# A change to a kernel

A Trainium2 kernel in raw Bass. Each change is traced through the code before it is run; then its result is given, and at the end why.

## The inputs

From the reference program:

~~~python
D_MODEL = 1024
BATCH = 1
SEQ = 512
DEPTH = 1
DEC_BATCH = 8
DEC_SEQ = 4
PAST_LEN = 1024
PAGE_SIZE = 128
MIX_WIDTH = D_MODEL
MLA_HEADS = 8
MLA_V_DIM = 64
MLA_NOPE_DIM = 64
MLA_ROPE_DIM = 32
MLA_Q_LORA = 256
MLA_KV_LORA = 128
MLA_WIDTH = MLA_HEADS * MLA_V_DIM
NSA_HEADS = 8
NSA_KV_HEADS = 2
NSA_HEAD_DIM = 64
NSA_GROUP = NSA_HEADS // NSA_KV_HEADS
NSA_WIDTH = NSA_HEADS * NSA_HEAD_DIM
NSA_KV_WIDTH = 2 * NSA_KV_HEADS * NSA_HEAD_DIM
CMP_BLOCK = 32
CMP_STRIDE = 16
SEL_BLOCK = 64
SEL_TOP_N = 16
WINDOW = 512
Q_BLOCK = 128
ROPE_THETA = 10000.0
RMS_EPS = 1e-6
LN_EPS = 1e-5
NEG_INF = -1e30
MLA_SCALE = (MLA_NOPE_DIM + MLA_ROPE_DIM) ** -0.5
NSA_SCALE = NSA_HEAD_DIM ** -0.5
ALPHA = (2 * DEPTH) ** 0.25
BETA = (8 * DEPTH) ** -0.25
IN_SPLITS = (MLA_Q_LORA, MLA_KV_LORA, MLA_ROPE_DIM, MLA_WIDTH, NSA_WIDTH, NSA_KV_WIDTH, NSA_KV_WIDTH, NSA_KV_WIDTH, 3 * NSA_HEADS, NSA_WIDTH)
kernel_name = 'hymba_mla_nsa_deepnorm_step'
~~~

The reference program's inputs, by name, type and shape:

~~~text
x_prompt: float32 [1, 512, 1024]
x_sample: float32 [8, 4, 1024]
cache_mla: float32 [1, 80, 128, 160]
cache_cmp_kv: float32 [1, 80, 128, 2, 2, 64]
cache_sel_kv: float32 [1, 80, 128, 2, 2, 64]
state_win_kv: float32 [1, 8, 512, 2, 2, 64]
page_table: int32 [8, 8]
w_in: float32 [1, 1024, 2744]
q_norm_g: float32 [1, 256]
w_uq: float32 [1, 256, 768]
kv_norm_g: float32 [1, 128]
w_uk: float32 [1, 128, 512]
w_uv: float32 [1, 128, 512]
cmp_pos_emb: float32 [1, 32, 2, 64]
cmp_w1: float32 [1, 2, 32, 64, 64]
cmp_b1: float32 [1, 2, 64]
cmp_w2: float32 [1, 2, 64, 64]
w_o: float32 [1, 1024, 1024]
ln_g: float32 [1, 1024]
ln_b: float32 [1, 1024]
~~~

## The kernel

This version passes the check below. Parts that the changes do not touch are left out, as marked.

~~~python
import math
from contextlib import ExitStack
import numpy as np
import concourse.bass as bass
from concourse import mybir
from concourse.alu_op_type import AluOpType as ALU
F32 = mybir.dt.float32
I32 = mybir.dt.int32
ACT = mybir.ActivationFunctionType
AX_X = mybir.AxisListType.X
P = 128
D_MODEL = 1024
SEQ = 512
DEC_B, DEC_T = 8, 4
PAST = 1024
PAGE = 128
PAGES = PAST // PAGE
NS_TOK = DEC_B * DEC_T
NTOK = SEQ + NS_TOK
PT = SEQ // P
NT = PT + 1
ST = PT
KC = D_MODEL // P
H = 8
G, HG = 2, 4
HD = 64
NOPE, ROPE, KVL, QL = 64, 32, 128, 256
QH = NOPE + ROPE
ROW = KVL + ROPE
MW = H * HD
KVW = 2 * G * HD
# ... lines 32 to 61 left out
def constants():
# ... lines 63 to 67 left out
    for t in range(NT):
        r = rows(t)
        pos = np.arange(r) + P * t if t < PT else PAST + np.arange(r) % DEC_T
# ... lines 71 to 85 left out
    for g in range(NG):
        s = np.arange(NS_TOK)
        b = GB * g + p // RB
        ok = (s[None, :] // DEC_T == b[:, None]) & (s[None, :] % DEC_T <= tok[:, None])
# ... lines 90 to 98 left out
class Uses:
    def __init__(self, n, bank0, steps, count):
        self.n, self.bank0, self.base, at = n, bank0, {}, 0
        for step in steps:
            if count(*step):
                self.base[step] = at
                at += count(*step)
    def at(self, *step, j=0):
        return self.base[step] + j
def weave(a, b):
    out, done, total = [], [0.0, 0.0], [sum(w for _, w in x) for x in (a, b)]
    at = [0, 0]
# ... lines 111 to 117 left out
KINDS = ("pcmp", "psel", "pwin", "pmla")
UNITS = ([(i, kind, h) for i in range(PT) for kind in KINDS[:3] for h in range(G if kind == "pcmp" else H)]
         + [(i, "pmla", h) for i in range(PT) for h in range(H)])
NU, N_NSA = len(UNITS), len(UNITS) - PT * H
BRANCHES = []
# ... lines 123 to 129 stand in the diff
BANKS_OF = {k: n // 4 for k, n in PAGES_OF.items()}
KEYS_T = {"mla": 4, "sel": 2, "win": 1}
def plan():
# ... lines 133 to 151 left out
    for t in range(NT):
        def chunks(k, half):
# ... lines 154 to 163 left out
    for n, x in enumerate(ITEMS):
# ... lines 165 to 183 left out
        if c:
            a, g = c
            mixed = body[:a]
# ... lines 187 to 208 left out
        i, kind, _ = UNITS[min(m, NU - 1)]
# ... lines 210 to 217 left out
    for m in range(N_NSA, NU + V_LAG):
        steps += slot(m)
        k, h = divmod(m - N_NSA, H)
        if h == 1 and k + 1 < PT:
            steps.append(("qup", k + 1))
        if h == 4 and k + 1 < PT:
            steps.append(("qh", k + 1))
        for n, m0 in OUT_AT.items():
            for d, kind in ((0, "mix"), (1, "out"), (2, "root"), (3, "norm_y")):
                if m - N_NSA == m0 + d:
                    steps.append((kind, n))
    steps += [(kind, NT - 1) for kind in ("mix", "out", "root", "norm_y")]
# ... lines 230 to 237 stand in the diff
def t_uses(kind, *a):
    if kind == "post":
        return 2 if a[0] == B_Q else 1
    if kind == "keys":
# ... lines 242 to 248 stand in the diff
def o_uses(kind, *a):
    return int(kind == "cmpout" or (kind == "pv" and a[0] != "win") or (kind == "pvalue" and spare_bank(*UNITS[a[0]])))
def v_uses(kind, *a):
    return int(kind == "pvalue" and UNITS[a[0]][2] == 0 and not spare_bank(*UNITS[a[0]]))
def build(nc, io):
    STEPS = plan()
# ... lines 255 to 260 stand in the diff
    LOADS = [(("sel", 0, 2), 5, None), (("sel", 0, 3), 6, None), (("sel", 0, 0), 4, ("mla", 0)),
             (("sel", 0, 1), 3, ("mla", 0)), (("win", 0, 0), 2, ("mla", 1)), (("win", 0, 1), 1, ("mla", 1)),
             (("sel", 1, 0), 0, ("mla", 1)), (("sel", 1, 1), 4, ("sel", 0)), (("sel", 1, 2), 3, ("sel", 0)),
# ... lines 264 to 272 left out
    with ExitStack() as ctx:
        def sb(name, parts, cols, dt=F32):
            return ctx.enter_context(nc.sbuf_tensor(name, [parts, cols], dt))
        def sem(name):
            return ctx.enter_context(nc.semaphore(name))
        psum = ctx.enter_context(nc.psum_tensor("psum", [P, 8, 512], F32))
        def bank_of(pool, u):
            return psum[:, pool.bank0 + u % pool.n, :]
# ... lines 281 to 283 left out
        wuk = sb("wuk", P, H * NOPE)
        wuv = sb("wuv", P, H * HD)
        w2 = sb("w2", HD, 2 * HD)
        b1 = sb("b1", HD, 2)
# ... lines 288 to 294 left out
        krT = sb("krT", QH, NTOK)
# ... lines 296 to 315 left out
        zs = zsil[:, :].rearrange("p (t n) -> p t n", t=NT)
# ... lines 317 to 347 left out
        hid = take(512, HD).rearrange("p (k g n) -> p k g n", k=2, g=G)
# ... lines 349 to 370 left out
        KT = take(4096, QH).rearrange("p (h n) -> p h n", h=H)
# ... lines 372 to 375 left out
        acc = bufA[:, 4896 - MW:4896]
        ezr = rtmp[:, :].rearrange("p (s n) -> p s n", s=2)
        otmp = rtmp[:, 512:1024]
# ... lines 379 to 393 left out
        biasv = take(2, HD)
        nmp = take(4 * H).rearrange("p (s h) -> p s h", s=4)
        lp = take(4 * H).rearrange("p (s h) -> p s h", s=4)
        coef = take(H)
# ... lines 398 to 404 stand in the diff
            eng.wait_ge(pool.full[u % pool.n], u // pool.n + 1)
        def wait_copied(eng, pool, u):
            eng.wait_ge(pool.free[u % pool.n], u // pool.n + 1)
        c_land = [sem(f"c_land{i}") for i in range(2)]
        m_land = [sem(f"m_land{i}") for i in range(DEC_B)]
        r_land = [sem(f"r_land{i}") for i in range(7)]
        sel_read = sem("sel_read")
        ident_in, const_in, page_in, wsmall_in, pos_in, wo_in, ln_in = (
            sem(n) for n in ("ident_in", "const_in", "page_in", "wsmall_in", "pos_in", "wo_in", "ln_in"))
        x_in = [sem(f"x_in{i}") for i in range(2)]
        w_in = [sem(f"w_in{i}") for i in range(2)]
        y_in = [sem(f"y_in{i}") for i in range(2)]
        y_out = [sem(f"y_out{i}") for i in range(2)]
        cmp_out, rows_out, win_copy, grow_out, grow_in = (
            sem(n) for n in ("cmp_out", "rows_out", "win_copy", "grow_out", "grow_in"))
        roped = sem("roped")
        sqrt_done = sem("sqrt_done")
        normed = sem("normed")
        z_recip = sem("z_recip")
        z_done = sem("z_done")
        gate_done = sem("gate_done")
        h_shift, h_exp, h_done = sem("h_shift"), sem("h_exp"), sem("h_done")
        q_roped = sem("q_roped")
        bd_ready = sem("bd_ready")
# ... lines 429 to 434 stand in the diff
        y_var, y_sqrt, y_done = sem("y_var"), sem("y_sqrt"), sem("y_done")
        act_own, dve_own, pool_own = sem("act_own"), sem("dve_own"), sem("pool_own")
        def own(eng, s):
            count = [0]
            def f(ins):
                count[0] += 1
                ins.then_inc(s, 1)
                eng.wait_ge(s, count[0])
            return f
        def nchunks(t):
# ... lines 445 to 458 stand in the diff
            return [(j, cuts[j], cuts[j + 1]) for j in range(4)]
        def value_bank(i, kind):
            pool = O if spare_bank(i, kind) else V
            return pool, pool.at("pvalue", UNITS.index((i, kind, 0)))
        def z_of(b, t):
            r = rows(t)
            return (zs[0:r, t, 0:MW], zs[0:r, t, MW:]) if b == B_ZMLA else (zs[0:r, t, MW:], ezr[0:r, (t + 1) % 2])
# ... lines 466 to 478 left out
        def _(sp):
# ... lines 480 to 483 left out
            def load_w(b):
                if b >= 2:
                    wait_full(sp, A, A.at("proj", b - 2, NT - 1))
# ... lines 487 to 490 left out
                return sp.value_load(ptab[0:1, b * PAGES + k:b * PAGES + k + 1], min_val=0,
                                     max_val=io["cache_mla"].shape[1] - 1)
# ... lines 493 to 499 stand in the diff
                        "a b (c s) k g d -> (a b c) (s k g d)", s=CMP_S)).then_inc(c_land[t % 2], 16)
                    return
# ... lines 502 to 520 left out
            sp.dma_start(wuk[:, :], io["w_uk"][0]).then_inc(wsmall_in, 16)
# ... lines 522 to 532 left out
            with nc.allow_non_contiguous_dma(reason="128 values"):
                sp.dma_start(b1[:, :], io["cmp_b1"][0].rearrange("k e -> e k")).then_inc(wsmall_in, 16)
# ... lines 535 to 545 left out
            for t in range(NT):
                wait_copied(sp, A, A.at("proj", B_CMPSEL, t))
# ... lines 548 to 557 left out
            for t in range(NT):
                sp.wait_ge(normed, t + 1)
                sp.wait_ge(roped, t + 1)
                dst = io["p_mla"][0, 0, t * P:(t + 1) * P] if t < PT else io["s_mla"][0].rearrange("b t f -> (b t) f")
                sp.dma_start(dst, row3[0:rows(t), t, :]).then_inc(rows_out, 16)
            sp.wait_ge(gate_done, NT)
            with nc.allow_non_contiguous_dma(reason="768 values"):
                sp.dma_start(gdram.rearrange("b (t h) -> t b h", h=H),
# ... lines 566 to 575 stand in the diff
                r = rows(t)
                dst = (io["p_sel"][0, 0, t * P:(t + 1) * P] if t < PT
                       else io["s_sel"][0].rearrange("b t k g d -> (b t) k g d"))
                sp.dma_start(dst.rearrange("t k g d -> t (k g d)"), kv3[0:r, t, KVW:2 * KVW]).then_inc(rows_out, 16)
                if t < PT:
# ... lines 581 to 586 left out
            for what, k, last in LOADS:
                if last is None:
                    wait_full(sp, A, A.at("proj", B_ZNSA, NT - 1))
                elif last[0] == "sel":
                    sp.wait_ge(sel_read, last[1] + 1)
                else:
                    wait_full(sp, O, O.at("pv", *(("sel", last[1]) if last[0] == "win" else last)))
# ... lines 594 to 602 left out
            wait_full(sp, A, A.at("score", *ITEMS[-1], 0))
            sp.dma_start(lng, io["ln_g"][0].partition_broadcast(P)).then_inc(ln_in, 16)
            sp.dma_start(lnb, io["ln_b"][0].partition_broadcast(P)).then_inc(ln_in, 16)
            wait_full(sp, O, O.at("pv", "sel", NG - 1))
            sp.dma_start(wo, io["w_o"][0].rearrange("(c p) n -> p c n", p=P)).then_inc(wo_in, 16)
            wait_full(sp, T, T.at("onsa"))
# ... lines 609 to 621 left out
            sp.wait_ge(rows_out, 16 * (NT + 2 * PT + 1 + DEC_B))
        @block.tensor
        def _(pe):
            def claim(pool, u):
                if u >= pool.n:
                    pe.wait_ge(pool.free[u % pool.n], u // pool.n)
                return bank_of(pool, u)
            def turn(out, in_):
                return pe.transpose(out, in_, ident[0:in_.shape[0], 0:in_.shape[0]])
            def turn_x(t):
                pe.wait_ge(x_in[t % 2], 16 * (t // 2 + 1))
                r = rows(t)
                for j in range(2):
# ... lines 635 to 639 left out
                    ins.then_inc(T.full[u % T.n], 1)
            def project(b, t):
# ... lines 642 to 657 left out
                ins.then_inc(A.full[u % A.n], 1)
            def post(b, t):
                r = rows(t)
                if b == B_MLA:
# ... lines 662 to 668 left out
                    turn(bank[0:QH, 3 * r:4 * r], row3[0:r, t, ROW - QH:ROW]).then_inc(T.full[u % T.n], 1)
                elif b == B_Q:
                    for v, src in enumerate((qraw, qrot)):
                        if v == 0:
                            wait_copied(pe, A, A.at("proj", b, t))
# ... lines 674 to 679 left out
                        ins.then_inc(T.full[u % T.n], 1)
                else:
                    pe.wait_ge(roped, 3 * NT + t + 1)
                    u = T.at("post", b, t)
                    bank = claim(T, u)
                    turn(bank[:, 0:r], kv3[0:r, t, KVW:KVW + G * HD])
                    turn(bank[:, r:2 * r], kv3[0:r, t, 2 * KVW:2 * KVW + G * HD]).then_inc(T.full[u % T.n], 1)
            def turn_chunks(t, k, half):
                n = nchunks(t)
                if k == 0 and half == 0:
# ... lines 690 to 712 stand in the diff
                bank = claim(O, u)
                wk, wv = w2[:, 0:HD], w2[:, HD:2 * HD]
                for g in range(G):
                    pe.matmul(bank[g * HD:(g + 1) * HD, 0:n], wk, hid[:, 0, g, 0:n], start=True, stop=True)
                for g in range(G):
                    if t < PT:
                        for s in range(2):
                            o = P + (s * G + g) * HD
                            ins = pe.matmul(bank[0:CH, o:o + HD], hid[:, 1, g, s * CH:(s + 1) * CH], wv,
# ... lines 722 to 726 left out
                ins.then_inc(O.full[u % O.n], 1)
            def query_up(first, q, r, half):
# ... lines 729 to 733 left out
                ins.then_inc(S.full[u % S.n], 1)
# ... lines 735 to 740 left out
            def turn_keys(kind, g, b):
# ... lines 742 to 747 left out
                for j in range(KEYS_T[kind]):
# ... lines 749 to 759 left out
                    ins.then_inc(T.full[u % T.n], 1)
            def score(kind, g, b):
# ... lines 762 to 765 left out
                for j in range(BANKS_OF[kind]):
# ... lines 767 to 774 left out
                    if b == GB - 1:
                        ins.then_inc(A.full[u % A.n], 1)
            def score_new(kind, g):
                u = S.at("new", kind, g)
                cols, new = slice(g * P, (g + 1) * P), slice(SEQ, NTOK)
# ... lines 780 to 786 left out
                ins.then_inc(S.full[u % S.n], 1)
# ... lines 788 to 797 left out
            def weigh(kind, g):
# ... lines 799 to 803 left out
                if kind == "mla":
                    new, v = row3[0:NS_TOK, ST, 0:KVL], slice(0, KVL)
                else:
                    col = KVW if kind == "sel" else 2 * KVW
                    new, v = kv3[0:NS_TOK, ST, col + G * HD:col + KVW], slice(G * HD, KVW)
# ... lines 809 to 818 left out
                ins.then_inc(sel_read if kind == "sel" else O.full[u % O.n], 1)
            def scores(n):
# ... lines 821 to 824 left out
                if kind == "pcmp":
                    if h == 0 and i == 0:
                        wait_copied(pe, O, O.at("cmpout", NT - 1))
# ... lines 828 to 830 left out
                elif kind == "pmla":
                    if h == 0:
                        for j in range(2):
                            wait_copied(pe, T, T.at("qh", i, j=j))
                    if h == 0 and i == 0:
                        for j in range(HG):
                            wait_copied(pe, S, S.at("kup", j))
                        pe.wait_ge(key_rows, 2)
                    ins = pe.matmul(bank[:, 0:keys], QT[:, i % 2, h, :], KT[:, h, 0:keys], start=True, stop=True)
                else:
                    if h == 0 and i == 0:
                        pe.wait_ge(pad_ready, 1 + int(kind == "pwin"))
# ... lines 843 to 845 left out
                ins.then_inc(S.full[u % S.n], 1)
            def turn_p(n):
# ... lines 848 to 853 left out
                ins.then_inc(T.full[u % T.n], 1)
            def values(n):
# ... lines 856 to 858 left out
                wait_copied(pe, T, T.at("pturn", n))
# ... lines 860 to 862 left out
                else:
                    if kind == "pmla" and h == 0 and i == 0:
                        for t in range(PT):
                            wait_copied(pe, S, S.at("vup", t))
# ... lines 867 to 874 left out
                if n + 1 == NU or UNITS[n + 1][:2] != (i, kind):
                    ins.then_inc(pool.full[u % pool.n], 1)
            pe.wait_ge(ident_in, 16)
            for step in STEPS:
# ... lines 879 to 885 left out
                elif kind == "pos":
                    pe.wait_ge(const_in, 16)
                    pe.wait_ge(pos_in, 32)
                    u = T.at("pos")
                    bank = claim(T, u)
                    for k in range(2):
                        ins = turn(bank[:, 16 * k:16 * k + 16], peN[:, k * P:(k + 1) * P])
                    ins.then_inc(T.full[u % T.n], 1)
# ... lines 894 to 908 stand in the diff
                    hidden(*a)
                elif kind == "cmpout":
                    compress_out(*a)
                elif kind == "wuk":
                    u = T.at(*step)
                    bank = claim(T, u)
                    for c in range(4):
                        h = 4 * a[0] + c
                        ins = turn(bank[0:NOPE, c * P:(c + 1) * P], wuk[:, h * NOPE:(h + 1) * NOPE])
                    ins.then_inc(T.full[u % T.n], 1)
# ... lines 919 to 921 left out
                elif kind == "qhead":
# ... lines 923 to 927 left out
                    ins.then_inc(T.full[u % T.n], 1)
                elif kind == "qlat":
                    for j in range(2):
                        wait_copied(pe, T, T.at("wuk", j))
                    wait_copied(pe, T, T.at("qhead"))
# ... lines 933 to 937 left out
                    ins.then_inc(S.full[u % S.n], 1)
                elif kind == "keys":
                    turn_keys(*a)
                elif kind == "score":
                    if step == ("score", "mla", 0, 0):
                        wait_copied(pe, S, S.at("qlat"))
# ... lines 944 to 952 left out
                elif kind == "oturn":
                    wait_copied(pe, O, O.at("pv", *a))
                    u = T.at(*step)
                    turn(claim(T, u)[:, 0:P], orow).then_inc(T.full[u % T.n], 1)
                elif kind == "omla":
                    wait_copied(pe, T, T.at("oturn", "mla", NG - 1))
# ... lines 959 to 964 left out
                    ins.then_inc(S.full[u % S.n], 1)
                elif kind == "cscore":
# ... lines 967 to 974 left out
                    ins.then_inc(S.full[u % S.n], 1)
                elif kind == "cturn":
# ... lines 977 to 980 left out
                    turn(bank[0:CH, P:2 * P], Pc[:, CH:2 * CH]).then_inc(T.full[u % T.n], 1)
                elif kind == "imp0":
                    wait_copied(pe, T, T.at("cturn", a[0]))
                    u = S.at(*step)
                    pe.matmul(claim(S, u)[:, 0:SEL_TILES], PcT[:, 0, :], C("imap")[0:CH, :], start=True,
                              stop=True).then_inc(S.full[u % S.n], 1)
                elif kind == "imp1":
                    wait_copied(pe, S, S.at("imp0", a[0]))
                    u = S.at(*step)
                    pe.matmul(claim(S, u)[:, 0:SEL_TILES], C("headsum"), impr, start=True,
                              stop=True).then_inc(S.full[u % S.n], 1)
                elif kind == "onsa":
                    wait_copied(pe, T, T.at("oturn", "sel", NG - 1))
# ... lines 994 to 997 left out
                    ins.then_inc(T.full[u % T.n], 1)
                elif kind == "kup":
                    j = a[0]
                    u = S.at(*step)
                    pe.matmul(claim(S, u), wuk[:, j * P:(j + 1) * P], ckvT[:, 0:SEQ], start=True,
                              stop=True).then_inc(S.full[u % S.n], 1)
                elif kind == "vup":
                    t = a[0]
                    u = S.at(*step)
                    pe.matmul(claim(S, u), ckvT[:, t * P:(t + 1) * P], wuv[:, :], start=True,
                              stop=True).then_inc(S.full[u % S.n], 1)
# ... lines 1009 to 1011 left out
                elif kind == "qh":
                    pe.wait_ge(q_roped, a[0] + 2)
                    for half in range(2):
# ... lines 1015 to 1019 left out
                        ins.then_inc(T.full[u % T.n], 1)
                elif kind == "pscore":
                    scores(*a)
                elif kind == "pturn":
# ... lines 1024 to 1026 left out
                elif kind == "mix":
                    n, t = a[0], ORDER[a[0]]
                    r = rows(t)
                    if n == 0:
                        wait_copied(pe, S, S.at("omla"))
                        wait_copied(pe, T, T.at("onsa"))
                    else:
                        pe.wait_ge(mixed, PT + n)
                    for j in range(2):
                        u = T.at(*step, j=j)
                        bank = claim(T, u)
                        for c in range(4):
                            ins = turn(bank[:, c * r:(c + 1) * r], zs[0:r, t, (4 * j + c) * P:(4 * j + c + 1) * P])
                        ins.then_inc(T.full[u % T.n], 1)
                elif kind == "out":
# ... lines 1042 to 1046 left out
                    if n == 0:
# ... lines 1048 to 1054 left out
                        ins.then_inc(S.full[u % S.n], 1)
                        continue
                    for half in range(2):
# ... lines 1058 to 1062 left out
                        ins.then_inc(S.full[u % S.n], 1)
        @block.scalar
        def _(act):
            ok = own(act, act_own)
            def arrive(pool, u):
                wait_full(act, pool, u)
                return bank_of(pool, u)
            def block_out(b, t):
# ... lines 1071 to 1078 left out
                if b == B_MLA:
# ... lines 1080 to 1084 left out
                    wait_copied(act, A, u)
# ... lines 1086 to 1126 left out
            def query_out(u, r, half):
                act.copy(qm[0:r, half * 4 * QH:(half + 1) * 4 * QH],
                         arrive(S, u)[0:r, 0:4 * QH]).then_inc(S.free[u % S.n], 1)
# ... lines 1130 to 1161 left out
            for step in STEPS:
# ... lines 1163 to 1168 left out
                    block_out(*a)
                elif kind == "chunks":
                    t, k, half = a
# ... lines 1172 to 1184 stand in the diff
                        query_out(S.at(*step) + half, NS_TOK, half)
                elif kind == "qlat":
                    u = S.at("qlat")
# ... lines 1188 to 1202 left out
                elif kind == "pv" and a[0] == "mla":
                    u = O.at(*step)
                    act.copy(orow, arrive(O, u)[:, 0:P]).then_inc(O.free[u % O.n], 1)
# ... lines 1206 to 1208 left out
                elif kind == "kup":
# ... lines 1210 to 1212 left out
                    act.copy(KT[0:NOPE, 2 * j + 1, :], bank[NOPE:P, :]).then_inc(S.free[u % S.n], 1)
# ... lines 1214 to 1216 left out
                elif kind == "qh":
                    u = T.at(*step, j=0)
                    act.copy(QT[:, a[0] % 2, 0:4, :],
                             arrive(T, u)[0:QH, :].rearrange("p (h n) -> p h n", h=4)).then_inc(T.free[u % T.n], 1)
# ... lines 1221 to 1230 left out
                elif kind == "root":
                    n, r = a[0], rows(ORDER[a[0]])
                    act.wait_ge(y_var, n + 1)
                    act.activation(lnr[0:r, n % 2:n % 2 + 1], bnag[0:r, n % 2, 1:2], ACT.Sqrt,
                                   bias=C("eps")[0:r, 1:2]).then_inc(y_sqrt, 1)
        @block.vector
        def _(dve):
            ok = own(dve, dve_own)
            def arrive(pool, u):
                wait_full(dve, pool, u)
                return bank_of(pool, u)
            def four(bank, n):
                return bank[:, 0:4 * n].rearrange("p (c n) -> p c n", c=4)
            def work_on(b, t):
                r = rows(t)
                u = A.at("proj", b, t)
                if b == B_MLA:
# ... lines 1248 to 1254 left out
                    dve.scalar_tensor_tensor(out=a[:, 0:QL], in0=a[:, 0:QL], scalar=rstd[0:r, t, 0:1],
                                             in1=gains[0:r, 0:QL], op0=ALU.mult, op1=ALU.mult).then_inc(normed, 1)
                elif b == B_WINGATE:
                    wait_copied(dve, A, u)
# ... lines 1259 to 1261 left out
            def post_out(b, t):
                r, c0 = rows(t), t * P
                u = T.at("post", b, t)
                if b == B_MLA:
# ... lines 1266 to 1268 left out
                    dve.tensor_copy(krT[NOPE:QH, c0:c0 + r], bank[NOPE:QH, 3 * r:4 * r]).then_inc(T.free[u % T.n], 1)
# ... lines 1270 to 1277 left out
            def compressed(t):
                u = O.at("cmpout", t)
                bank = arrive(O, u)
                if t < PT:
# ... lines 1282 to 1284 left out
                else:
                    ok(dve.memset(vcbd, 0.0))
                    dve.tensor_copy(kcT[:, SEQ:NTOK], bank[:, 0:CHP])
                    for hh in range(HG):
                        s = slice(hh * CHP, (hh + 1) * CHP)
                        ins = dve.tensor_copy(vcbd[s, :, hh * HD:(hh + 1) * HD],
# ... lines 1291 to 1298 stand in the diff
                dve.memset(hid[:, :, :, n - 1:n], 0.0)
                for k in range(2):
# ... lines 1301 to 1307 stand in the diff
                e, h = hez[:, :, :, 0:n], hid[:, :, :, 0:n]
                ok(dve.tensor_scalar(e, e, 1.0, None, ALU.add))
                ok(dve.reciprocal(e, e))
                dve.tensor_tensor(h, h, e, ALU.mult).then_inc(h_done, 1)
            def minimum(pool, u, out, src, mask, scale, least):
                dve.tensor_tensor_reduce(out, src, mask, -scale, CLAMP, ALU.add, ALU.min, least).then_inc(
                    pool.free[u % pool.n], 1)
            def newest(kind, g):
                u, at = S.at("new", kind, g), PAGES_OF[kind] * P
# ... lines 1317 to 1319 left out
            def minima(kind, g):
# ... lines 1321 to 1334 left out
                for j in range(n):
                    wait_copied(dve, A, A.at("score", kind, g, 0) + j)
                wait_copied(dve, S, S.at("new", kind, g))
# ... lines 1338 to 1406 left out
            def branch_out(i, kind):
# ... lines 1408 to 1411 left out
                pool, u = value_bank(i, kind)
                bank = heads(arrive(pool, u))
                ok(dve.tensor_scalar(coef, lp[:, k, :], 1e-30, None, ALU.max))
                ok(dve.reciprocal(coef, coef))
# ... lines 1416 to 1430 stand in the diff
                kind, a = step[0], step[1:]
                if kind == "x":
                    u, r = T.at(*step, j=1), rows(a[0])
                    dve.tensor_copy(xT[:, 4:8, a[0] * P:a[0] * P + r], four(arrive(T, u), r)).then_inc(T.free[u % T.n], 1)
# ... lines 1435 to 1440 left out
                elif kind == "pos":
                    u = T.at("pos")
                    dve.tensor_copy(peT, arrive(T, u)[:, 0:32].rearrange("p (k n) -> p k n", k=2)).then_inc(
# ... lines 1444 to 1452 stand in the diff
                elif kind == "hid" and a[1] == 1:
                    hidden_sum(a[0])
                elif kind == "hsilu":
                    hidden_silu(a[0])
                elif kind == "zrecip":
                    wait_copied(dve, A, A.at("proj", *a))
                    e = z_of(*a)[1]
                    ok(dve.tensor_scalar(e, e, 1.0, None, ALU.add))
# ... lines 1461 to 1463 left out
                elif kind == "wuk":
                    u = T.at(*step)
                    dve.tensor_copy(wukT[:, a[0] * 512:(a[0] + 1) * 512], arrive(T, u)[0:NOPE, :]).then_inc(
# ... lines 1467 to 1487 left out
                elif kind == "pv" and a[0] == "win":
                    u = O.at("pv", "sel", a[1])
                    dve.tensor_copy(orow, arrive(O, u)[:, 0:P]).then_inc(O.free[u % O.n], 1)
                elif kind == "oturn" and a[0] == "sel":
                    nsa_out(a[1])
                elif kind == "omla":
                    u = S.at("omla")
                    zm = zs[0:NS_TOK, ST, 0:MW]
                    dve.tensor_tensor(zm, arrive(S, u)[0:NS_TOK, :], zm, ALU.mult).then_inc(S.free[u % S.n], 1)
                elif kind == "cscore":
# ... lines 1498 to 1500 left out
                    dve.tensor_scalar(cmin, cmin, 1.0, None, ALU.mult).then_inc(cp_min, 1)
                elif kind == "cnorm":
# ... lines 1503 to 1506 left out
                    dve.tensor_scalar(Pc[:, CH:], Pc[:, 0:CH], grow[:, 0, a[0]:a[0] + 1], None, ALU.mult).then_inc(cp_norm, 1)
# ... lines 1508 to 1511 left out
                elif kind in ("imp0", "imp1"):
                    u = S.at(*step)
                    dve.tensor_copy(impr if kind == "imp0" else impm, arrive(S, u)[:, 0:SEL_TILES]).then_inc(
                        S.free[u % S.n], 1)
                elif kind == "drop":
                    wait_copied(dve, S, S.at("imp1", a[0]))
# ... lines 1518 to 1528 left out
                elif kind == "qh":
                    u = T.at(*step, j=1)
                    dve.tensor_copy(QT[:, a[0] % 2, 4:8, :],
                                    arrive(T, u)[0:QH, :].rearrange("p (h n) -> p h n", h=4)).then_inc(T.free[u % T.n], 1)
# ... lines 1533 to 1543 left out
                elif kind == "out":
# ... lines 1545 to 1559 left out
                    for half in range(2 if n else 0):
                        u = S.at(*step, j=half)
                        yh = y[:, half * 512:(half + 1) * 512]
                        dve.scalar_tensor_tensor(out=yh, in0=yh, scalar=ALPHA, in1=arrive(S, u)[0:r, :],
                                                 op0=ALU.mult, op1=ALU.add).then_inc(S.free[u % S.n], 1)
# ... lines 1565 to 1567 left out
                elif kind == "norm_y":
# ... lines 1569 to 1576 left out
                    dve.scalar_tensor_tensor(out=y, in0=y, scalar=root, in1=lnb[0:r], op0=ALU.mult,
                                             op1=ALU.add).then_inc(y_done, 1)
        @block.gpsimd
        def _(pool):
            ok = own(pool, pool_own)
            def rope(out, x, r, n, d, t, table, done, value):
# ... lines 1583 to 1593 left out
                pool.tensor_tensor(out, ta, tb, ALU.add).then_inc(done, 1)
# ... lines 1595 to 1597 left out
            def silu(b, t):
# ... lines 1599 to 1601 left out
                pool.tensor_tensor(z, z, e, ALU.mult).then_inc(z_done, 1)
                pool.wait_ge(z_done, n)
            pool.wait_ge(const_in, 16)
            turns = 0
            for step in STEPS:
                if step[0] == "zrecip" and step[1:] != (B_ZNSA, NT - 1):
# ... lines 1608 to 1614 stand in the diff
                        s = slice(g * HD, (g + 1) * HD)
                        ins = pool.tensor_copy(padK[s, j, g, :], (selKT, winKT)[j][s, 0:SEQ])
                    ins.then_inc(pad_ready, 1)
# ... lines 1618 to 1623 left out
                wait_copied(pool, A, A.at("proj", b, t))
# ... lines 1625 to 1638 left out
            wait_full(pool, A, A.at("proj", B_ZNSA, NT - 1))
            ok(pool.memset(bufA[:, 0:2 * SR], 0.0))
            for dst, src in ((qnbd, qnT3), (qrbd, qrT3)):
                for g in range(G):
                    s = slice(g * HD, (g + 1) * HD)
                    ins = pool.tensor_copy(dst[s].rearrange("p (t h) -> p h t", h=H)[:, g * HG:(g + 1) * HG, :],
                                           src[s, :, SEQ:NTOK])
            ins.then_inc(bd_ready, 1)
            pool.wait_ge(bd_ready, 1)
            for half in range(2):
# ... lines 1649 to 1661 stand in the diff
                    rope_queries(P, step[1], step[1] + 2)
    return nc
    return nc
# ... lines 1665 to 1667 left out
_OUTS = [("y_prompt", (1, SEQ, D_MODEL)), ("y_sample", (DEC_B, DEC_T, D_MODEL)), ("p_mla", (1, 1, SEQ, ROW)),
         ("p_cmp", (1, 1, SEQ, 2, G, HD)), ("p_sel", (1, 1, SEQ, 2, G, HD)), ("p_win", (1, 1, SEQ, 2, G, HD)),
         ("s_mla", (1, DEC_B, DEC_T, ROW)), ("s_cmp", (1, DEC_B, DEC_T, 2, G, HD)),
         ("s_sel", (1, DEC_B, DEC_T, 2, G, HD)), ("s_win", (1, DEC_B, WIN, 2, G, HD))]
# ... lines 1672 to 1688 left out
~~~

## The check

Each version is built for the chip and then run in the instruction-level simulator with its race detector on. The run must end, and the outputs must be finite and agree with the reference within bounds. A version can fail by a data race, a semaphore race, a deadlock, NaN or inf, wrong values, a read of memory that it has not written, or a refusal by the build. The simulator fills memory that was never written with NaN and refuses most reads of bytes that still belong to an earlier tile. The race detector takes semaphore waits and drains, with what follows from them, as order. Queue order serves between TensorE's matmuls and transposes, except in the row-tile case below; on another engine it does not order a compute instruction's write after an earlier compute instruction's read, whatever the distance. It also counts as data races, when nothing orders them, two engines on one PSUM bank and 32-partition quadrant, reads included; two matmuls from different row tiles of one tiling mode into one bank and quadrant; and two Pool instructions in which different Q7 cores both read or both write the same 16 partitions, the cores being counted from each operand's start partition. A wait on an engine's compute instruction covers its earlier compute instructions. Most reads of SBUF or PSUM bytes last written under another tensor's name are refused, padding included.

## Change 1, to the kernel above

~~~diff
--- before.py
+++ after.py
@@ -123,7 +123,7 @@
 for _u in UNITS:
     if _u[:2] not in BRANCHES:
         BRANCHES.append(_u[:2])
-T_LAG, V_LAG = 2, 4
+T_LAG, V_LAG = 3, 5
 ORDER = [ST] + list(range(PT))
 ITEMS = [("mla", 0), ("mla", 1), ("sel", 0), ("win", 0), ("sel", 1), ("win", 1)]
 PAGES_OF = {"mla": PAGES, "sel": PAGES, "win": WIN // PAGE}
@@ -230,8 +230,8 @@
     return steps
 OUT_AT = {0: 12, 1: 18, 2: 24, 3: 30}
 def s_uses(kind, *a):
-    return {"bias": 1, "qup_s": 2, "qlat": 1, "omla": 1, "new": 1, "cscore": 1, "imp0": 1, "imp1": 1, "kup": 1,
-            "vup": 1, "qup": 2, "pscore": 1}.get(kind, 0) + (a[1] == 0 if kind == "hid" else 0) + (
+    return {"qup_s": 2, "qlat": 1, "omla": 1, "new": 1, "cscore": 1, "imp0": 1, "imp1": 1, "kup": 1,
+            "vup": 1, "qup": 2, "pscore": 1}.get(kind, 0) + (
                 1 + (a[0] > 0) if kind == "out" else 0)
 def a_uses(kind, *a):
     return 1 if kind == "proj" else BANKS_OF[a[0]] if kind == "score" and a[2] == 0 else 0
@@ -242,7 +242,7 @@
         return KEYS_T[a[0]]
     if kind == "probs":
         return PAGES_OF[a[0]] // 4 + 1
-    return {"x": 2, "pos": 1, "wuk": 1, "chunks": 2, "qhead": 1, "cturn": 1, "oturn": 1, "onsa": 1, "qh": 2, "pturn": 1,
+    return {"x": 2, "pos": 1, "wuk": 1, "qhead": 1, "cturn": 1, "oturn": 1, "onsa": 1, "qh": 2, "pturn": 1,
             "mix": 2}.get(kind, 0)
 def spare_bank(i, kind, h=0):
     return kind == "pmla" and i % 2 == 1 and h == 0
@@ -255,6 +255,8 @@
     A = Uses(2, 0, STEPS, a_uses)
     S = Uses(2, 2, STEPS, s_uses)
     T = Uses(2, 4, STEPS, t_uses)
+    K = Uses(2, 2, STEPS, lambda kind, *a: 2 if kind == "chunks" else 0)
+    B = Uses(1, 7, STEPS, lambda kind, *a: int(kind == "bias" or (kind == "hid" and a[1] == 0)))
     O = Uses(1, 6, STEPS, o_uses)
     V = Uses(1, 7, STEPS, v_uses)
     SLOT, SLOTS = 2048, 5
@@ -398,7 +400,7 @@
         bnst = take(12).rearrange("p (s n) -> p s n", s=2)
         bnag = take(4).rearrange("p (s n) -> p s n", s=2)
         lnr = take(2)
-        for pool, name in ((A, "a"), (S, "s"), (T, "t"), (O, "o"), (V, "v")):
+        for pool, name in ((A, "a"), (S, "s"), (T, "t"), (O, "o"), (V, "v"), (K, "c"), (B, "b")):
             pool.full = [sem(f"{name}_full{i}") for i in range(pool.n)]
             pool.free = [sem(f"{name}_free{i}") for i in range(pool.n)]
         def wait_full(eng, pool, u):
@@ -429,6 +431,7 @@
         pad_ready = sem("pad_ready")
         sp_min, sp_exp, sp_norm = sem("sp_min"), sem("sp_exp"), sem("sp_norm")
         cp_min, cp_exp, cp_norm = sem("cp_min"), sem("cp_exp"), sem("cp_norm")
+        summed = sem("summed")
         mixed = sem("mixed")
         key_rows = sem("key_rows")
         p_exp = sem("p_exp")
@@ -445,14 +448,14 @@
             return P if t < PT else CHP
         def chunks_out(copy, eng, t, k, j):
             n = nchunks(t)
-            u = T.at("chunks", t, k, j // 2, j=j % 2)
-            wait_full(eng, T, u)
-            bank = bank_of(T, u)[:, 0:4 * n].rearrange("p (c z n) -> p c z n", c=2, z=2)
+            u = K.at("chunks", t, k, j // 2, j=j % 2)
+            wait_full(eng, K, u)
+            bank = bank_of(K, u)[:, 0:4 * n].rearrange("p (c z n) -> p c z n", c=2, z=2)
             for g in range(G):
                 for z in range(2):
                     ins = copy(chT[z * HD:(z + 1) * HD, k, g, 2 * j:2 * j + 2, 0:n],
                                bank[g * HD:(g + 1) * HD, :, z, :])
-            ins.then_inc(T.free[u % T.n], 1)
+            ins.then_inc(K.free[u % K.n], 1)
         def parts(b):
             w = BLK[b][1]
             cuts = [0, HD, 2 * HD, 3 * HD, w] if b == B_WINGATE else [j * w // 4 for j in range(5)]
@@ -493,7 +496,7 @@
             def load_chunks(t):
                 dst = ring[:, t % 2 * 2 * SLOT:(t % 2 + 1) * 2 * SLOT]
                 if t >= 2:
-                    wait_full(sp, T, T.at("chunks", t - 2, 1, 1, j=1))
+                    wait_full(sp, K, K.at("chunks", t - 2, 1, 1, j=1))
                 if t == PT:
                     sp.wait_ge(cmp_out, 16 * NT)
                     sp.dma_start(dst[0:CHP, :], io["p_cmp"].rearrange(
@@ -566,10 +569,10 @@
                              gate3[0:NS_TOK, ST, :].rearrange("p (b h) -> p b h", b=3)).then_inc(grow_out, 16)
                 sp.wait_ge(grow_out, 16)
                 sp.dma_start(grow, gdram.rearrange("b (g p) -> p b g", p=P)).then_inc(grow_in, 16)
-            wait_full(sp, T, T.at("chunks", PT - 1, 1, 1, j=1))
+            wait_full(sp, K, K.at("chunks", PT - 1, 1, 1, j=1))
             for b in range(1, DEC_B):
                 if b == GB:
-                    wait_full(sp, T, T.at("chunks", PT, 1, 1, j=1))
+                    wait_full(sp, K, K.at("chunks", PT, 1, 1, j=1))
                 load_pages(mla_pages(b), m_land[b], b, io["cache_mla"][0])
             for t in range(NT):
                 sp.wait_ge(roped, 3 * NT + t + 1)
@@ -690,23 +693,23 @@
                     pe.wait_ge(c_land[t % 2], 16 * (2 * PAGES * (t // 2) + (2 * PAGES if t < PT else 1)))
                 src = ring[0:n, t % 2 * 2 * SLOT:(t % 2 + 1) * 2 * SLOT].rearrange("p (s k f) -> p s k f", k=2, f=G * HD)
                 for j in (2 * half, 2 * half + 1):
-                    u = T.at("chunks", t, k, half, j=j % 2)
-                    bank = claim(T, u)
+                    u = K.at("chunks", t, k, half, j=j % 2)
+                    bank = claim(K, u)
                     for c in range(4):
                         ins = turn(bank[:, c * n:(c + 1) * n], src[:, 4 * j + c, k, :])
-                    ins.then_inc(T.full[u % T.n], 1)
+                    ins.then_inc(K.full[u % K.n], 1)
             def hidden(t, k):
                 n = nchunks(t)
-                u = S.at("hid", t, 0)
-                bank = claim(S, u) if k == 0 else bank_of(S, u)
+                u = B.at("hid", t, 0)
+                bank = claim(B, u) if k == 0 else bank_of(B, u)
                 for j in range(4):
-                    wait_copied(pe, T, T.at("chunks", t, k, j // 2, j=j % 2))
+                    wait_copied(pe, K, K.at("chunks", t, k, j // 2, j=j % 2))
                 out = bank.rearrange("p (k g n) -> p k g n", k=2, g=G)[:, k, :, 0:n]
                 for c in range(8):
                     ins = pe.matmul(out, w1[:, k, c, :, :].rearrange("p r e -> p (r e)"), chT[:, k, :, c, 0:n],
                                     start=(c == 0), stop=(c == 7))
                 if k == 1:
-                    ins.then_inc(S.full[u % S.n], 1)
+                    ins.then_inc(B.full[u % B.n], 1)
             def compress_out(t):
                 pe.wait_ge(h_done, t + 1)
                 n, u = nchunks(t), O.at("cmpout", t)
@@ -894,15 +897,15 @@
                 elif kind == "bias":
                     pe.wait_ge(wsmall_in, 16 * 11)
                     wait_copied(pe, T, T.at("pos"))
-                    u = S.at("bias")
-                    bank = claim(S, u)
+                    u = B.at("bias")
+                    bank = claim(B, u)
                     for k in range(2):
                         for r in range(2):
                             for c in range(8):
                                 ins = pe.matmul(bank[0:HD, k:k + 1], w1[:, k, c, r, :],
                                                 peT[:, k, 8 * r + c:8 * r + c + 1],
                                                 start=(r == 0 and c == 0), stop=(r == 1 and c == 7))
-                    ins.then_inc(S.full[u % S.n], 1)
+                    ins.then_inc(B.full[u % B.n], 1)
                 elif kind == "chunks":
                     turn_chunks(*a)
                 elif kind == "hid":
@@ -1172,13 +1175,13 @@
                     chunks_out(act.copy, act, t, k, 2 * half)
                 elif kind == "hid" and a[1] == 1:
                     t, n = a[0], nchunks(a[0])
-                    bh = arrive(S, S.at("hid", t, 0))[HD:P, :].rearrange("p (k g n) -> p k g n", k=2, g=G)
+                    bh = arrive(B, B.at("hid", t, 0))[HD:P, :].rearrange("p (k g n) -> p k g n", k=2, g=G)
                     if t >= 1:
-                        wait_copied(act, S, S.at("hid", t - 1, 0))
+                        wait_copied(act, B, B.at("hid", t - 1, 0))
                     act.copy(hsh[:, :, :, 0:n - 1], bh[:, :, :, 1:n]).then_inc(h_shift, 1)
                 elif kind == "hexp":
                     t, n = a[0], nchunks(a[0])
-                    wait_copied(act, S, S.at("hid", t, 0))
+                    wait_copied(act, B, B.at("hid", t, 0))
                     act.activation(hez[:, :, :, 0:n], hid[:, :, :, 0:n], ACT.Exp, scale=-1.0).then_inc(h_exp, 1)
                 elif kind == "qup_s":
                     for half in range(2):
@@ -1291,8 +1294,8 @@
                                               bank[s, P:2 * P].rearrange("p (g d) -> p g d", g=G))
                 ins.then_inc(O.free[u % O.n], 1)
             def hidden_sum(t):
-                n, u = nchunks(t), S.at("hid", t, 0)
-                bank = arrive(S, u)[0:HD, :].rearrange("p (k g n) -> p k g n", k=2, g=G)
+                n, u = nchunks(t), B.at("hid", t, 0)
+                bank = arrive(B, u)[0:HD, :].rearrange("p (k g n) -> p k g n", k=2, g=G)
                 dve.wait_ge(h_shift, t + 1)
                 if t >= 1:
                     wait_full(dve, O, O.at("cmpout", t - 1))
@@ -1301,7 +1304,7 @@
                     ins = dve.scalar_tensor_tensor(out=hid[:, k, :, 0:n - 1], in0=bank[:, k, :, 0:n - 1],
                                                    scalar=biasv[:, k:k + 1], in1=hsh[:, k, :, 0:n - 1],
                                                    op0=ALU.add, op1=ALU.add)
-                ins.then_inc(S.free[u % S.n], 1)
+                ins.then_inc(B.free[u % B.n], 1)
             def hidden_silu(t):
                 n = nchunks(t)
                 dve.wait_ge(h_exp, t + 1)
@@ -1416,15 +1419,15 @@
                 if kind != "pmla":
                     ok(dve.tensor_tensor(coef, coef, gate3[:, i, b * H:(b + 1) * H], ALU.mult))
                 dst = acc if kind == "pcmp" else otmp
+                sums = m - (m + 2) // 3 if kind != "pmla" else 2 * PT
+                if kind == "pcmp" and i:
+                    dve.wait_ge(mixed, i)
+                elif sums:
+                    dve.wait_ge(summed, sums)
                 dve.tensor_tensor(heads(dst), bank, coef.unsqueeze(2).broadcast_to([P, H, HD]), ALU.mult).then_inc(
                     pool.free[u % pool.n], 1)
-                wait_copied(dve, pool, u)
-                if kind in ("psel", "pwin"):
-                    ok(dve.tensor_tensor(acc, acc, otmp, ALU.add))
-                if kind == "pwin":
-                    z = zs[:, i, MW:]
-                    dve.tensor_tensor(z, z, acc, ALU.mult).then_inc(mixed, 1)
                 if kind == "pmla":
+                    wait_copied(dve, pool, u)
                     z = zs[:, i, 0:MW]
                     dve.tensor_tensor(z, z, otmp, ALU.mult).then_inc(mixed, 1)
             for step in STEPS:
@@ -1444,9 +1447,9 @@
                         T.free[u % T.n], 1)
                 elif kind == "bias":
                     dve.wait_ge(const_in, 16)
-                    u = S.at("bias")
-                    dve.tensor_tensor(biasv, arrive(S, u)[0:HD, 0:2], b1[:, :], ALU.add).then_inc(S.free[u % S.n], 1)
-                    wait_copied(dve, S, u)
+                    u = B.at("bias")
+                    dve.tensor_tensor(biasv, arrive(B, u)[0:HD, 0:2], b1[:, :], ALU.add).then_inc(B.free[u % B.n], 1)
+                    wait_copied(dve, B, u)
                 elif kind == "chunks":
                     t, k, half = a
                     chunks_out(dve.tensor_copy, dve, t, k, 2 * half + 1)
@@ -1608,7 +1611,7 @@
                     silu(*step[1:])
                 if step[0] == "pad":
                     j = step[1]
-                    wait_full(pool, S, S.at("hid", NT - 1, 0))
+                    wait_full(pool, B, B.at("hid", NT - 1, 0))
                     ok(pool.memset(padK[:, j], 0.0))
                     wait_copied(pool, T, T.at("post", B_WINGATE, NT - 1))
                     for g in range(G):
@@ -1649,13 +1652,25 @@
                 wait_copied(pool, S, S.at("qup_s") + half)
             rope_queries(NS_TOK, ST, 1)
             silu(B_ZNSA, NT - 1)
-            for j in range(2):
-                wait_full(pool, S, S.at("kup", 2 * j))
-                for h in range(4 * j, 4 * j + 4):
-                    ins = pool.tensor_copy(KT[NOPE:QH, h, :], krT[NOPE:QH, 0:SEQ])
-                ins.then_inc(key_rows, 1)
-                pool.wait_ge(key_rows, j + 1)
             for step in STEPS:
+                if step[0] == "branch" and step[2] in ("psel", "pwin"):
+                    i, kind = step[1:]
+                    bank, u = value_bank(i, kind)
+                    wait_copied(pool, bank, u)
+                    n = 2 * i + 1 + int(kind == "pwin")
+                    pool.tensor_tensor(acc, acc, otmp, ALU.add).then_inc(summed, 1)
+                    pool.wait_ge(summed, n)
+                    if kind == "pwin":
+                        z = zs[:, i, MW:]
+                        pool.tensor_tensor(z, z, acc, ALU.mult).then_inc(mixed, 1)
+                        pool.wait_ge(mixed, i + 1)
+                if step[0] == "kup" and step[1] % 2 == 0:
+                    j = step[1] // 2
+                    wait_full(pool, S, S.at(*step))
+                    for h in range(4 * j, 4 * j + 4):
+                        ins = pool.tensor_copy(KT[NOPE:QH, h, :], krT[NOPE:QH, 0:SEQ])
+                    ins.then_inc(key_rows, 1)
+                    pool.wait_ge(key_rows, j + 1)
                 if step[0] == "qup":
                     for half in range(2):
                         wait_copied(pool, S, S.at(*step) + half)
~~~

### Trace

1. The diff, in order.
   - `T_LAG, V_LAG` become 3, 5: later `pturn`, `pvalue` and `branch` steps.
   - `s_uses` loses `bias` and `hid`; `t_uses` loses `chunks`.
   - New pools: `K` (2 banks from bank 2, `chunks`) and `B` (1 bank, bank 7, `bias` and `hid`). Semaphores c_full/c_free, b_full/b_free and `summed` are added.
   - `chunks_out`, `load_chunks`, the page loads and `turn_chunks` move from T to K.
   - `hidden`, `bias`, the ScalarE `hid` and `hexp`, `hidden_sum` and the `pad` wait move from S to B.
   - `branch_out`: the `acc += otmp` sum and the `z *= acc` product leave VectorE, which now waits on `mixed` or `summed`.
   - GpSimd: these two operations enter the STEPS loop, and the `key_rows` copies move there at their `kup` steps.

2. Bank rotation. `chunks` took 2 T uses per step, over 5 tiles, 2 k and 2 halves: 40 uses, even. From S go 1 `bias` and 5 `hid`: 6, even. Later uses with u//n shift consistently because they are all derived from `at`. K u=0 sits in bank 2 (ScalarE copies it) and u=1 in bank 3 (VectorE copies it). u=2 waits c_free0 >= 1; the last, u=39, waits c_free1 >= 19. The counts agree.

3. Does K collide with S, both on banks 2 and 3? S's first two claims wait for nothing. `hidden(t, k)` waits on TensorE for all four K copies of its (t, k). For t=4, k=1 that covers the last copies, so any S use placed after `hid(4,1)` is ordered. Where `qup_s` falls in the first part of `plan()` is left out, so no finding rests on this.

4. Does B collide with V, both on bank 7? `hidden_sum(4)` reads B after `h_shift`, hence after ScalarE's read. VectorE then finishes `h_done`, and `compress_out(4)` waits `h_done >= 5` on TensorE. Later V matmuls in the TensorE queue are behind that. `bias` is u=0; `hid(0,0)` is u=1 and waits b_free >= 1; `hid(4,0)` is u=5 and waits b_free >= 5. The two k halves share one bank as before, at disjoint columns, and each group closes before the next opens. Closed.

5. Could the single B bank deadlock? `hid(t+1,0)` waits for `hidden_sum(t)`, which waits for `cmpout(t-1)` to be full. A cycle needs `cmpout(t-1)` to be issued after `hid(t+1,0)`. The order is in left-out lines, and no printed line gives that cycle.

6. `acc` and `otmp`, with m read as the branch index; its definition is left out. Branch 1 (psel, i=0): sums = 1 - 1 = 0, no wait. Branch 2 (pwin): 2 - 1 = 1, so the second `otmp` write follows the first sum's read. Branch 4 (psel, i=1): 4 - 2 = 2. Branch 11 (pwin, i=3): 11 - 4 = 7. All match the earlier sums. The `pcmp` write into `acc` for i >= 1 waits `mixed >= i`, after GpSimd's product has read `acc`. GpSimd reads `acc` and `otmp` after `wait_copied(pool, bank, u)`, whose VectorE increment covers the earlier `acc` write. All operands are in SBUF, legal for GpSimd. GpSimd also waits on itself between sum and product.

7. `key_rows` moved: `kup` 0 then 2 each wait for S full, and `pmla` unit 0 waits `key_rows >= 2`. These copies must come no later than that score in STEPS, otherwise TensorE would need a later step. The slots of the last NSA units come after the first `pmla` scores by the lag: the NSA unit N_NSA-1 has its value in slot N_NSA+4. So `branch(3, pwin)` lies after `kup`, and `key_rows` does not order the last GpSimd product ahead of the `pmla` work.

8. Who increments `mixed` now? GpSimd: `pool.tensor_tensor(z, z, acc, ALU.mult).then_inc(mixed, 1)`, four times, followed by `pool.wait_ge(mixed, i + 1)`. VectorE: `dve.tensor_tensor(z, z, otmp, ALU.mult).then_inc(mixed, 1)` for each `pmla`. Formerly both were on VectorE. For i=0..2 there is no `pmla` increment yet: VectorE's following `pcmp` waits `mixed >= i`, and its `pmla` comes after those. For i=3, GpSimd's wait is `mixed >= 4`, with 3 already present.

9. Does anything hold VectorE's first `pmla` increment behind GpSimd's fourth? In `branch_out(0, "pmla")` the added wait is `summed >= 2 * PT` = 8. That eighth increment belongs to the sum, the instruction before GpSimd's product. After it, GpSimd runs `z *= acc` with `mixed` +1, while VectorE may run `heads(dst)`, wait for its own free, run its product and add `mixed` +1. No `mixed >= 4` wait stands before VectorE's product. The two products touch different columns (MW: against 0:MW), so the bytes do not race, but the semaphore does.

10. Is there an indirect order through query roping? `q_roped` is incremented by GpSimd in program order. `qup(1)` is at slot N_NSA+1, before `branch(3,pwin)` at about N_NSA+4. `qup(2)` is at N_NSA+9, after it, and its first printed TensorE consumer is `qh(2)`: k=1, h=4, slot N_NSA+12, appended after `slot(m)`. The last value of `pmla` i=0 is unit N_NSA+7, also slot N_NSA+12, inside `slot(m)`. The loop ends at NU+V_LAG-1, so the last branch must lie in its value's own slot. `branch(0,pmla)` thus precedes `qh(2)`, and `qh(2)` does not order it. `pmla` i=0 needs only early roping and `key_rows`. The `summed` wait is therefore the only printed tie.

11. Consequence: with `mixed` at 3, GpSimd's `wait_ge(mixed, 4)` may be met by its own product or by VectorE's first `pmla` product. TensorE's `pe.wait_ge(mixed, PT + n)` at n=1 wants 5. In time, the VectorE one is some eight units later, so the numbers would probably be right. Order is judged from waits, however, and the Trainium skill's big-picture page states that engines run in parallel and synchronise only through semaphores.

12. Weighing. Pool rotation, bank 7 and the `summed` counts close; the S/K handover and the single-B-bank cycle hang on left-out order. The `mixed` semaphore has two unordered incrementers at the 3 to 4 step with a wait on that value, independent of timing. The forecast is a report of a semaphore race on `mixed`; a data race at the bank 2 and 3 handover is the weaker alternative.

Verdict before the run: it fails with a semaphore race (chance of passing: 17 in 100).

### Result

The version failed with a semaphore race.

~~~text
SemaphoreRace: DVE (I-7766) increments semaphore 179:mixed from 4 to 5 and is not ordered after Pool (I-8249)'s wait for it >= 4, which can be met by Pool (I-8246) (incremented it to 4) and also by this update: on hardware the wait may pass after either.
~~~

## Trying a fix

Step 9 found this fault: DVE (I-7766), the first `pmla` product, raises `mixed` from 4 to 5 unordered against Pool's (I-8249) wait for 4, met by Pool's I-8246. `summed >= 8` precedes that product. VectorE must wait for `mixed >= PT` instead.

~~~diff
--- before.py
+++ after.py
@@ -1420,6 +1420,8 @@
                     ok(dve.tensor_tensor(coef, coef, gate3[:, i, b * H:(b + 1) * H], ALU.mult))
                 dst = acc if kind == "pcmp" else otmp
-                sums = m - (m + 2) // 3 if kind != "pmla" else 2 * PT
-                if kind == "pcmp" and i:
+                sums = m - (m + 2) // 3
+                if kind == "pmla":
+                    dve.wait_ge(mixed, PT)
+                elif kind == "pcmp" and i:
                     dve.wait_ge(mixed, i)
                 elif sums:
~~~

Every `pmla` increment now follows GpSimd's four, so it is ordered after the increments that Pool's wait counted, and TensorE's 5 means four GpSimd products and one VectorE product. The dropped `summed` wait is implied, as GpSimd waits for 8 before its last product. No cycle appears: `branch(3, pwin)` needs no `pmla` result on a printed line. Left-out waits on `mixed`, or a second race at banks 2 and 3, remain the smaller risk. Chance of passing: 83 in 100.

The patched version passed the check.

The run confirms the cure: each VectorE increment of `mixed` now follows GpSimd's fourth; the patched version was not run on a chip. "VectorE must wait for `mixed >= PT` instead" overstates it. The `summed` wait could stay, with the new wait just before the `z` product. As placed, the patch gives up the overlap of the first `pmla` write of `otmp` with GpSimd's last product.

## Why change 1 failed

The deciding rule is the race detector's. An increment that could meet a wait without being counted by it is safe only when it is ordered after the wait, or after the increments that the wait counted. In the kernel before the change, every printed increment of `mixed` was on VectorE, and no printed GpSimd wait stood on it.

Chip harm is unclear, not run. TensorE's old wait was sound by counting: a total of 4 + n with at most 4 from each engine gives at least n from each. VectorE's `pcmp` waits precede every `pmla` increment. Only GpSimd's own wait could pass early, before its product finished. Whether its later work then touches those bytes depends on left-out lines of `rope_queries`.

The trace in hindsight. Step 9 decided it, and it holds. Step 11 names TensorE's wait for 5, but does not add that any 5 still contain tile 0's two products, so that wait was safe for data. Steps 3 and 5 (banks 2 and 3 handover, single B bank cycle) rested on left-out order; the patched version keeps both arrangements and passes, which settles them for the simulator. The reading of `m` in step 6 was also a guess about a left-out line.

To carry over. When part of a sequence moves to another engine but keeps its counting semaphore, list every incrementer and check each against every wait on it. An order taken from an instruction before the increment does not cover the increment or the wait after it.
